# Reordering the opening of the manual schedule: first squares, weight loads and splits around the shared "g" slots

A Trainium2 kernel in Tile, reviewed for correctness before it was run.

## The reference

~~~python
import jax, jax.numpy as jnp
from jax import lax
import numpy as np
D_MODEL = 1024
BATCH = 1
SEQ = 256
DEPTH = 1
DEC_BATCH = 1
DEC_SEQ = 2048
PAST_LEN = 128
GRID_W = 64
WIN_ROWS = 8
WIN_COLS = 16
NA_HEADS = 8
NA_HEAD_DIM = D_MODEL // 16
NA_WIDTH = NA_HEADS * NA_HEAD_DIM
F_GROUPS = 8
F_GROUP_DIM = D_MODEL // 16
F_WIDTH = F_GROUPS * F_GROUP_DIM
MIX_WIDTH = NA_WIDTH + F_WIDTH
IN_WIDTH = 4 * NA_WIDTH + 2 * F_WIDTH
Q_BLOCK_COLS = 16
N_COL_BLOCKS = GRID_W // Q_BLOCK_COLS
K_SLAB_COLS = 2 * Q_BLOCK_COLS
RMS_EPS = 1e-6
NEG_INF = -1e30
kernel_name = 'hybrid_na_fourier_encoder'
def rms_norm(x, g):
    xf = x.astype(jnp.float32)
    inv = lax.rsqrt(jnp.mean(xf * xf, axis=-1, keepdims=True) + RMS_EPS)
    return (xf * inv * g.astype(jnp.float32)).astype(x.dtype)
def _column_geometry():
    q_cols = np.arange(GRID_W).reshape(N_COL_BLOCKS, Q_BLOCK_COLS)
    win_start = np.clip(q_cols - WIN_COLS // 2, 0, GRID_W - WIN_COLS)
    slab_start = np.clip(np.arange(N_COL_BLOCKS) * Q_BLOCK_COLS - WIN_COLS // 2,
                         0, GRID_W - K_SLAB_COLS)
    slab_cols = slab_start[:, None] + np.arange(K_SLAB_COLS)[None, :]
    kc = slab_cols[:, None, :]
    valid = (kc >= win_start[:, :, None]) & (kc < win_start[:, :, None] + WIN_COLS)
    col_off = np.clip(kc - q_cols[:, :, None] + WIN_COLS - 1, 0, 2 * WIN_COLS - 2)
    return slab_cols, valid, col_off
def neighbourhood_attention(q, k, v, rpb):
    b, s, _ = q.shape
    rows = s // GRID_W
    kr = min(WIN_ROWS, rows)
    slab_cols, valid, col_off = _column_geometry()
    to_grid = lambda t: t.reshape(b, rows, GRID_W, NA_HEADS, NA_HEAD_DIM)
    qg, kg, vg = to_grid(q), to_grid(k), to_grid(v)
    bias_table = rpb.astype(jnp.float32)
    scale = NA_HEAD_DIM ** -0.5
    def one_row(r):
        rs = jnp.clip(r - kr // 2, 0, rows - kr)
        q_row = lax.dynamic_index_in_dim(qg, r, axis=1, keepdims=False)
        q_blk = q_row.reshape(b, N_COL_BLOCKS, Q_BLOCK_COLS, NA_HEADS, NA_HEAD_DIM)
        k_slab = lax.dynamic_slice_in_dim(kg, rs, kr, axis=1)[:, :, slab_cols]
        v_slab = lax.dynamic_slice_in_dim(vg, rs, kr, axis=1)[:, :, slab_cols]
        logits = jnp.einsum('bjqhd,bijkhd->bhjqik', q_blk, k_slab).astype(jnp.float32) * scale
        row_off = rs + jnp.arange(kr) - r + WIN_ROWS - 1
        bias = bias_table[:, row_off[None, None, :, None], col_off[:, :, None, :]]
        logits = jnp.where(valid[:, :, None, :], logits + bias, NEG_INF)
        shp = logits.shape
        p = jax.nn.softmax(logits.reshape(shp[:4] + (kr * K_SLAB_COLS,)), axis=-1).reshape(shp)
        out = jnp.einsum('bhjqik,bijkhd->bjqhd', p.astype(v.dtype), v_slab)
        return out.reshape(b, GRID_W, NA_WIDTH)
    out = lax.map(one_row, jnp.arange(rows))
    return jnp.swapaxes(out, 0, 1).reshape(b, s, NA_WIDTH)
def fourier_mix(u, w_f, b_f):
    b, s, _ = u.shape
    ug = u.astype(jnp.float32).reshape(b, s, F_GROUPS, F_GROUP_DIM)
    spec = jnp.fft.fft2(ug, axes=(1, 3), norm='ortho')
    mixed = spec.real.reshape(b, s, F_WIDTH).astype(u.dtype)
    return mixed @ w_f + b_f
def encoder_layer(x, w_in, rpb, w_fourier, b_fourier, g_pre, g_na, g_f, w_out, g_post):
    h = rms_norm(x, g_pre)
    proj = h @ w_in
    q, k, v, z_a, u_f, z_f = jnp.split(
        proj, [NA_WIDTH, 2 * NA_WIDTH, 3 * NA_WIDTH, 4 * NA_WIDTH, 4 * NA_WIDTH + F_WIDTH], axis=-1)
    y_a = neighbourhood_attention(q, k, v, rpb)
    y_f = fourier_mix(u_f, w_fourier, b_fourier)
    mixed = jnp.concatenate([rms_norm(y_a, g_na) * jax.nn.silu(z_a),
                             rms_norm(y_f, g_f) * jax.nn.silu(z_f)], axis=-1)
    out = mixed @ w_out
    return x + rms_norm(out, g_post)
def setup_inputs(seed: int = 0) -> dict:
    key = jax.random.key(seed)
    ks = jax.random.split(key, 12)
    f32 = jnp.float32
    nrm = lambda k, shp: jax.random.normal(k, shp, f32)
    return {
        'x_prompt': nrm(ks[0], (BATCH, SEQ, D_MODEL)),
        'x_sample': nrm(ks[1], (DEC_BATCH, DEC_SEQ, D_MODEL)),
        'w_in': nrm(ks[2], (DEPTH, D_MODEL, IN_WIDTH)) * D_MODEL ** -0.5,
        'rpb': nrm(ks[3], (DEPTH, NA_HEADS, 2 * WIN_ROWS - 1, 2 * WIN_COLS - 1)) * 0.5,
        'w_fourier': nrm(ks[4], (DEPTH, F_WIDTH, F_WIDTH)) * F_WIDTH ** -0.5,
        'b_fourier': nrm(ks[5], (DEPTH, F_WIDTH)) * 0.01,
        'g_pre': 1.0 + 0.1 * nrm(ks[6], (DEPTH, D_MODEL)),
        'g_na': 1.0 + 0.1 * nrm(ks[7], (DEPTH, NA_WIDTH)),
        'g_f': 1.0 + 0.1 * nrm(ks[8], (DEPTH, F_WIDTH)),
        'w_out': nrm(ks[9], (DEPTH, MIX_WIDTH, D_MODEL)) * MIX_WIDTH ** -0.5,
        'g_post': 1.0 + 0.1 * nrm(ks[10], (DEPTH, D_MODEL)),
    }
def reference(x_prompt, x_sample, w_in, rpb, w_fourier, b_fourier, g_pre, g_na, g_f, w_out, g_post):
    y_prompt = x_prompt
    y_sample = x_sample
    for l in range(DEPTH):
        y_prompt = encoder_layer(y_prompt, w_in[l], rpb[l], w_fourier[l], b_fourier[l],
                                 g_pre[l], g_na[l], g_f[l], w_out[l], g_post[l])
        y_sample = encoder_layer(y_sample, w_in[l], rpb[l], w_fourier[l], b_fourier[l],
                                 g_pre[l], g_na[l], g_f[l], w_out[l], g_post[l])
    return (y_prompt, y_sample)
_drawn_inputs = setup_inputs
def setup_inputs(seed=0):
    import zlib
    import numpy as np
    out = dict(_drawn_inputs(seed))
    spreads = {}
    factors = {'b_fourier': 7.811}
    for name, (base, spread) in spreads.items():
        noise = np.random.default_rng([zlib.crc32(name.encode()), seed]).standard_normal(out[name].shape)
        drawn = base * np.exp(spread * noise) if base else spread * noise
        out[name] = __import__('jax').numpy.asarray(drawn.astype(out[name].dtype))
    for name, factor in factors.items():
        out[name] = (out[name] * factor).astype(out[name].dtype)
    return out
~~~

## The kernel before

This version deadlocked:

~~~text
DeadlockException: Deadlock detected!
Tile xl_168 (needed by I-170, InstTensorTensor from kernel.py::244) is waiting for a slot of tag 'g' of pool 'gp' (bufs=13); all of that tag's slots are held by wr_157, wr_159, xh_121, xh_139, xh_152, xh_167, xl_122, xl_140, xl_153, xr_110, xr_116, xr_132, xr_145.
If the tiles on a line above must be live at the same time, raise bufs= for their tag or give some of them another tag.
  line 1273, in kernel: with tile.TileContext(nc) as tc:
~~~

Parts that the change does not touch are left out, as marked.

~~~python
from collections import deque
from contextlib import ExitStack
import numpy as np
import concourse.bacc as bacc
import concourse.bass as bass
import concourse.tile as tile
from concourse import mybir
from concourse.bass_utils import run_bass_kernel_spmd
F32 = mybir.dt.float32
F32R = mybir.dt.float32r
AF = mybir.ActivationFunctionType
ALU = mybir.AluOpType
PSUM = bass.MemoryType.PSUM
DRAM = bass.MemoryType.DRAM
TP, TS = 256, 2048
T = TP + TS
D = 1024
KC = 8
NA = 512
EPS = 1e-6
BIG = 1e30
NCOL = 1154
NG = 13
NK = 21
ORDER = [0, 1, 8, 2, 3, 4, 5, 6, 7]
LAG = 2
FS = 2
YS = 0
FN = 4
YB = 3
FR = 8
FR0 = 7
AS = 8
XP = range(5, 16, 2)
AR = 24
WS0 = 1
PB = 2
WB = 2
EB = 3
MEND = 59
SQ = 288
MJ = 0
SJ = 1
LASTN = 3
TD = 6
MAN = {mybir.EngineType.Activation, mybir.EngineType.DVE, mybir.EngineType.Pool, mybir.EngineType.SP}
# ... lines 47 to 160 left out
def build(tc, A, O):
# ... lines 162 to 164 left out
    cst = es.enter_context(tc.tile_pool(name="cst", bufs=1))
    dr = es.enter_context(tc.tile_pool(name="dr", bufs=1, space=DRAM))
    qD = dr.tile([4, 128, T], F32, name="qD")
    kD = dr.tile([4, 128, T], F32, name="kD")
    vD = dr.tile([2, 36, 32, 512], F32, name="vD")
    zD = dr.tile([2, 512, T], F32, name="zD")
    ZD = dr.tile([128, 16, 512], F32, name="ZD")
    uD = dr.tile([TP, 512], F32, name="uD")
    oD = dr.tile([T, D], F32, name="oD")
    yD = dr.tile([2, 4, 128, T], F32, name="yD")
    woD = dr.tile([2, 2, 4, 128, D], F32, name="woD")
    ident = cst.tile([128, 128], F32, name="ident")
    ones = cst.tile([128, 1], F32, name="ones")
    nc.vector.memset(ones, 1.0)
    epst = cst.tile([128, 1], F32, name="epst")
    nc.vector.memset(epst, EPS)
    gpre = cst.tile([128, KC], F32, name="gpre")
    gmix = cst.tile([128, KC], F32, name="gmix")
    bfs = cst.tile([128, 4], F32, name="bfs")
    invt = cst.tile([128, 18], F32, name="invt")
    invf = cst.tile([128, 18], F32, name="invf")
    inva = cst.tile([128, 18], F32, name="inva")
    dnyq = cst.tile([128, 2], F32, name="dnyq")
    cm = cst.tile([128, 2, 40], F32, name="cm")
    rmask = cst.tile([128, 11], F32, name="rmask")
    pf = ExitStack()
    gp = es.enter_context(tc.tile_pool(name="gp", bufs=NG))
    ph = ExitStack()
    hp = ph.enter_context(tc.tile_pool(name="hp", bufs=1))
    st = ph.enter_context(tc.tile_pool(name="st", bufs=2))
    ps = es.enter_context(tc.tile_pool(name="ps", bufs=3, space=PSUM))
    mmc = [0]
    def mmt(n):
        x = mmc[0] % 5 > 2
        mmc[0] += 1
        return ps.tile([128, n], F32, tag="t" if x else "a", name="mm", bufs=2 if x else 3)
    inv_all = hp.tile([128, T], F32, name="inv_all")
    onesq = hp.tile([128, 128], F32, name="onesq")
    nc.gpsimd.memset(onesq, 1.0)
    def gt(shape, dtype, name):
        return gp.tile(shape, dtype, tag="g", name=name)
    def load(shape, src, name):
        t = gt(shape, F32, name)
        nc.sync.dma_start(t, src)
        return t
    US = [128, 2, 512]
    BS = [128, KC, 128]
    W = {"v": [], "u": []}
    wt = []
    wn = [0]
    def chunk():
        if wn[0] % 3 == 0:
            wt.append(hp.tile([128, 3, 512], F32R, tag="k6", name="wc", bufs=NK))
        wn[0] += 1
        return wt[-1][:, (wn[0] - 1) % 3]
    def split_w(m, src, ks=range(2)):
        for k in ks:
            h, l = chunk(), chunk()
            g = gpre[:, len(W[m]):len(W[m]) + 1]
            nc.scalar.activation(h, src[:, k], AF.Copy, scale=g)
            nc.vector.scalar_tensor_tensor(out=l, in0=src[:, k], scalar=g, in1=h.bitcast(F32),
                                           op0=ALU.mult, op1=ALU.subtract)
            W[m].append((h, l))
    def fold_u(raw):
        t = gt(US, F32, "uc")
        gj = raw.rearrange("p k (g j) -> p k g j", j=64)
        hgs = t.rearrange("p k (h g s) -> p k h g s", h=2, s=32)
        for k in range(2):
            nc.scalar.copy(hgs[:, k, :, :, 0], gj[:, k, :, ::32].rearrange("p g h -> p h g"))
        for h, op in ((0, ALU.add), (1, ALU.subtract)):
            nc.gpsimd.tensor_tensor(out=hgs[:, :, h, :, 1:], in0=gj[:, :, :, 1:32], in1=gj[:, :, :, 63:32:-1], op=op)
        return t
    def xload(c):
        xs[c] = load(BS, A["xt"][c] if c < 2 else A["xs"][c - 2], "xr")
    def x_split(c, ks=slice(0, 8)):
        if c not in xh:
            xh[c] = gt(BS, F32R, "xh"), gt(BS, F32R, "xl")
        h, l = xh[c][0][:, ks], xh[c][1][:, ks]
        nc.scalar.copy(h, xs[c][:, ks])
        (nc.gpsimd if c in XP else nc.vector).tensor_tensor(out=l, in0=xs[c][:, ks], in1=h.bitcast(F32),
                                                            op=ALU.subtract)
    def x_square(c):
        xr = xs.pop(c)
        nc.scalar.activation(xr, xr, AF.Square)
        if c % 2 == 0:
            sqs_[c] = st.tile([128, 256], F32, tag="sq", name="sq")
        nc.vector.tensor_reduce(out=sqs_[c - c % 2][:, c % 2 * 128:c % 2 * 128 + 128],
                                in_=xr.rearrange("p k t -> p t k"), axis=mybir.AxisListType.X, op=ALU.add)
    def stats(c):
        p = ps.tile([128, 256], F32, tag="c", name="pst", bufs=1)
        nc.tensor.matmul(p, onesq, sqs_.pop(c), start=True, stop=True)
        s, y, t = [st.tile([128, 256], F32, tag="r" + x, name="r" + x, bufs=1) for x in "syt"]
        nc.vector.tensor_scalar(s, p, 1.0 / D, EPS, ALU.mult, ALU.add)
        nc.scalar.activation(y, s, AF.Sqrt)
        nc.vector.reciprocal(y, y)
        newton(nc, y, s, t)
        nc.vector.tensor_tensor(out=y, in0=y, in1=t, op=ALU.mult)
        for x in range(2):
            yx = y[:, 128 * x:128 * x + 128]
            nc.vector.tensor_tensor_reduce(out=t[:, 128 * x:128 * x + 128], in0=yx, in1=ident, scale=1.0, scalar=0.0,
                                           op0=ALU.mult, op1=ALU.add, accum_out=invt[:, c + x:c + x + 1])
            if c:
                nc.scalar.copy(inv_all[:, TP:].rearrange("p (a b x n) -> p n b a x", b=2, x=8, n=16)[:, c + x - 2],
                               yx.rearrange("p (b a x) -> p b a x", b=2, x=8))
        if c == 0:
            nc.scalar.copy(inv_all[:, :TP], y)
    def p_mm(m, c, kps):
        if (m, c) not in acc:
            acc[m, c] = mmt(512)
        xh_, xl_ = xh[c]
        for kk in range(2 * kps[0], 2 * kps[-1] + 2):
            mm3(nc, acc[m, c], xh_[:, kk], xl_[:, kk], W[m][kk][0], W[m][kk][1], kk == 0, kk == KC - 1)
    def v_out(c):
        o = st.tile([128, 512], F32, tag="f", name="vo", bufs=3)
        nc.scalar.activation(o, acc.pop(("v", c)), AF.Copy, scale=invt[:, c:c + 1])
        if c < 2:
            nc.sync.dma_start(vD[c, :4].rearrange("r c e -> (r c) e"), o)
        else:
            nc.sync.dma_start(vD[:, 4:].rearrange("b r (h n) e -> n b (r h) e", n=16)[c - 2], o)
    pend = []
    def u_stage1(n2, uh, ul):
        pz = ps.tile([128, 512], F32, tag="b", name="pz", bufs=2)
        mm3(nc, pz, f1h, f1l, uh, ul, True, True)
        z = st.tile([128, 512], F32, tag="f", name="z", bufs=3)
        nc.vector.tensor_copy(z, pz)
        nc.sync.dma_start(ZD[:, n2, :], z)
    def u_out(g):
        p = acc.pop(("u", g))
        if pend:
            u_stage1(*pend.pop())
        if g < 2:
            o = st.tile([128, 512], F32, tag="f", name="uo", bufs=3)
            nc.scalar.activation(o, p, AF.Copy, scale=invt[:, g:g + 1])
            nc.sync.dma_start(uD[g * 128:g * 128 + 128, :], o)
            return
        uh = st.tile([128, 512], F32R, tag="e", name="uh", bufs=6)
        nc.scalar.activation(uh, p, AF.Copy, scale=invt[:, g:g + 1])
        ul = st.tile([128, 512], F32R, tag="e", name="ul", bufs=6)
        nc.vector.scalar_tensor_tensor(out=ul, in0=p, scalar=invt[:, g:g + 1], in1=uh.bitcast(F32),
                                       op0=ALU.mult, op1=ALU.subtract)
        pend.append((g - 2, uh, ul))
    NX = ((0, 0), (0, 1), (1, 0), (1, 1))
    bop = {}
    nx = {}
    def n_load(sg):
        for kh, b in NX:
            nx[kh, b] = hp.tile([128, 4, 384], F32, tag="k6", name="nx", bufs=NK)
            nc.sync.dma_start(nx[kh, b], A["xq"][sg, kh, b])
    def n_scale(sg, kh, b, k):
        v = nx[kh, b][:, k].rearrange("p (a j) -> p a j", a=3)
        iv = inv_all[:, 768 * sg:768 * sg + 768].rearrange("p (a b j) -> p b a j", a=3, b=2)[:, b]
        g = gpre[:, 4 * kh + k:4 * kh + k + 1]
        nc.vector.scalar_tensor_tensor(out=v, in0=v, scalar=g, in1=iv, op0=ALU.mult, op1=ALU.mult)
    def n_diff(x):
        T2 = lambda o, i, j, op: nc.gpsimd.tensor_tensor(out=o, in0=i, in1=j, op=op)
        if x == 0:
            nx["t3"] = hp.tile([128, 4, 384], F32, tag="k6", name="nt", bufs=NK)
            T2(nx["t3"], nx[1, 1], nx[0, 1], ALU.subtract)
            T2(nx[0, 1], nx[0, 1], nx[0, 0], ALU.subtract)
        elif x == 1:
            T2(nx[0, 0], nx["t3"], nx[0, 0], ALU.add)
        else:
            T2(nx[1, 0], nx[0, 0], nx[1, 0], ALU.subtract)
    BSRC = ((0, 0), (1, 0), (0, 0), "t3", (0, 1), (1, 1), (1, 0))
    def b_split(j):
        h, l = [hp.tile([128, 4, 384], F32R, tag="k6", name="x" + x, bufs=NK) for x in "hl"]
        src = nx[BSRC[j]]
        nc.scalar.copy(h, src)
        nc.vector.tensor_tensor(out=l, in0=src, in1=h.bitcast(F32), op=ALU.subtract)
        bnew[j] = h, l
        if j in (0, 1):
            n_diff(j + 1)
    ASRC = ((0, 0), (0, 1), 1, 2, 0, 3, (1, 1))
    def w_load(i):
        wr[i] = [load(BS, A["wz"][2 * (i % 8) + x], "wr") for x in range(2)]
    def w_sums(i):
        h = lambda f, k: wr[i][f][:, 4 * k:4 * k + 4]
        o = [gt([128, 2, 4, 128], F32R, "ws") for x in range(4)]
        r = [x[:, 1].bitcast(F32) for x in o]
        T2 = lambda o, i, j, op: nc.gpsimd.tensor_tensor(out=o, in0=i, in1=j, op=op)
        T2(r[0], h(1, 0), h(1, 1), ALU.add)
        T2(r[1], r[0], h(0, 0), ALU.subtract)
        T2(r[2], h(0, 0), h(1, 0), ALU.subtract)
        T2(r[3], h(0, 1), r[1], ALU.subtract)
        wo[i] = o
    def a_split(i, j):
        x = ASRC[j]
        if type(x) is tuple:
            o = gt([128, 2, 4, 128], F32R, "wa")
            src = wr[i][x[0]][:, 4 * x[1]:4 * x[1] + 4]
        else:
            o = wo[i][x]
            src = o[:, 1].bitcast(F32)
        if i % 8 < 6:
            nc.scalar.copy(o[:, 0], src)
            nc.vector.tensor_tensor(out=o[:, 1], in0=src, in1=o[:, 0].bitcast(F32), op=ALU.subtract)
        else:
            nc.scalar.activation(o[:, 0], src, AF.Copy, scale=-0.125)
            nc.vector.scalar_tensor_tensor(out=o[:, 1], in0=src, scalar=-0.125, in1=o[:, 0].bitcast(F32),
                                           op0=ALU.mult, op1=ALU.subtract)
        aop[i, j] = o
    bnew, aop, wr, wo = {}, {}, {}, {}
    man = ExitStack()
    man.enter_context(tc.manual_schedule(engines=MAN))
    warm = cst.tile([128, 1], F32, name="warm")
    nc.scalar.activation(warm, ones, AF.Sqrt)
    f1 = st.tile([128, 128], F32, name="f1", bufs=1)
    f1h = st.tile([128, 128], F32R, name="f1h", bufs=1)
    f1l = st.tile([128, 128], F32R, name="f1l", bufs=1)
    sqs_, acc, xs, xh = {}, {}, {}, {}
    raw = {0: gt(US, F32, "wr")}
    nc.sync.dma_start(raw[0][:, 0], A["wv"][0][:, 0])
    nc.sync.dma_start(gpre, A["gpre"])
    xs[0] = gt(BS, F32, "xr")
    nc.sync.dma_start(xs[0][:, :4], A["xt"][0][:, :4])
    nc.sync.dma_start(raw[0][:, 1], A["wv"][0][:, 1])
    nc.sync.dma_start(xs[0][:, 4:], A["xt"][0][:, 4:])
    raw[1] = load(US, A["wv"][1], "wr")
    xload(1)
    split_w("v", raw[0][:, 0:1], (0,))
    x_split(0, slice(0, 4))
    split_w("v", raw[0][:, 1:2], (0,))
    x_split(0, slice(4, 8))
    raw[2] = load(US, A["wv"][2], "wr")
    xload(2)
    split_w("v", raw[1])
    x_split(1)
    raw[3] = load(US, A["wv"][3], "wr")
    xload(3)
    split_w("v", raw[2])
    x_split(2)
    nc.sync.dma_start(ident, A["ident"])
    for x in range(2):
        raw[4 + x] = load(US, A["wu"][x], "wr")
    split_w("v", raw[3])
    x_split(3)
    for c, kps in ((0, (0, 1)), (1, (0, 1)), (0, (2,)), (1, (2,)), (2, (0, 1, 2)), (0, (3,)), (1, (3,)), (2, (3,)),
                   (3, range(4))):
        p_mm("v", c, kps)
    for c in range(2):
        x_square(c)
    raw[6] = load(US, A["wu"][2], "wr")
    nc.sync.dma_start(f1, A["f1"])
    split_w("u", fold_u(raw[4]))
    raw[7] = load(US, A["wu"][3], "wr")
    stats(0)
    split_w("u", fold_u(raw[5]))
    for c in range(2):
        v_out(c)
    for c in range(2, 4):
        x_square(c)
    xload(4)
    split_w("u", fold_u(raw[6]))
    stats(2)
    split_w("u", fold_u(raw[7]))
    for c in range(2, 4):
        v_out(c)
    nc.scalar.copy(f1h, f1)
    nc.vector.tensor_tensor(out=f1l, in0=f1, in1=f1h.bitcast(F32), op=ALU.subtract)
    x_split(4)
    x_square(4)
    for c in range(5, 8):
        xload(c)
    for kps in (0, 1), (2,), (3,):
        for c in range(4):
            p_mm("u", c, kps)
    x_split(5)
    x_square(5)
    for c in range(4):
        u_out(c)
    for c in range(4, 18):
        if c < 15:
            x_split(c + 2)
            x_square(c + 2)
        if c == 14:
            x_split(17)
            x_square(17)
        if c + 4 < 18:
            xload(c + 4)
        p_mm("v", c, range(4))
        if c % 2 == 0 and c < 14:
            stats(c)
        if c in (14, 15):
            if c == 14:
                stats(14)
            else:
                stats(16)
        v_out(c)
        if c == 5:
            for t, n in ((gmix, "gmix"), (bfs, "bf"), (dnyq, "dnyq"), (rmask, "rmask")):
                nc.sync.dma_start(t, A[n])
            nc.sync.dma_start(cm, A["cmask"].rearrange("p (b x) -> p b x", b=2))
        if c == 12:
            n_load(0)
        if c == 13:
            w_load(0)
        if c == 15:
            w_sums(0)
            w_load(1)
        if c in (15, 16):
            for kh, b in NX[2 * (c - 15):2 * (c - 15) + 2]:
                for k in range(4):
                    n_scale(0, kh, b, k)
        if c == 16:
            n_diff(0)
            for j in range(3):
                a_split(0, j)
            b_split(0)
        if c == 17:
            for j in range(3, 7):
                a_split(0, j)
            b_split(1)
        p_mm("u", c, range(4))
        u_out(c)
    for j in range(2, 7):
        b_split(j)
    man.close()
    for i in range(24):
        sg, pr = divmod(i, 8)
        kind, blk = divmod(2 * pr, 4)
        if pr == 0:
            bop = dict(bnew)
        o = [st.tile([128, 768], F32, tag="f", name="f", bufs=3) for x in range(2)]
        uu = {}
        def e_(name):
            uu[name] = st.tile([128, 384], F32, tag="e", name=name, bufs=6)
            return uu[name]
        def dst(f, b):
            if kind % 2 == 0:
                return o[f].rearrange("p (x b c) -> p b x c", b=2, c=32)[:, b]
            if kind == 1:
                return o[f].rearrange("p (a b j) -> p b a j", b=2, j=128)[:, b]
            return o[f].rearrange("p (a b r c) -> p b a r c", b=2, r=4, c=32)[:, b, :, :, ::-1]
        def src(a):
            if kind % 2 == 0:
                return a.rearrange("p (x c) -> p x c", c=32)
            if kind == 1:
                return a.rearrange("p (a j) -> p a j", j=128)
            return a.rearrange("p (a r c) -> p a r c", r=4, c=32)
        def comb(f, b, u, p, op=ALU.add):
            nc.vector.tensor_tensor(out=dst(f, b), in0=src(uu[u]), in1=src(p), op=op)
        def store(f):
            if kind < 2:
                global_silu[0] = nc.scalar.activation(o[f], o[f], AF.Silu)
                nc.sync.dma_start(zD[kind, (blk + f) * 128:(blk + f) * 128 + 128, 768 * sg:768 * sg + 768], o[f])
            else:
                nc.sync.dma_start((kD if kind == 2 else qD)[blk + f, :, 768 * sg:768 * sg + 768], o[f])
        global_silu = [None]
        for j in range(7):
            if i < 23:
                if j == 0:
                    w_sums(i + 1)
                a_split(i + 1, j)
            if j == 3 and i < 22:
                w_load(i + 2)
            if sg < 2:
                if pr == 3 and j == 4:
                    n_load(sg + 1)
                x = 7 * (pr - 4) + j
                if 0 <= x < 16:
                    n_scale(sg + 1, *NX[x // 4], x % 4)
                if x == 16:
                    n_diff(0)
                if x == 19:
                    b_split(0)
                if pr == 7 and j:
                    b_split(j)
            if j == 5 and i < 16:
                hf, c = divmod(i // 2, 4)
                if i % 2 == 0:
                    wraw = load([128, D], A["wo"][hf, c], "wr")
                else:
                    g = gmix[:, hf * 4 + c:hf * 4 + c + 1]
                    oh = gt([128, D], F32R, "wh")
                    nc.scalar.activation(oh, wraw, AF.Copy, scale=g)
                    ol = gt([128, D], F32R, "wl")
                    nc.vector.scalar_tensor_tensor(out=ol, in0=wraw, scalar=g, in1=oh.bitcast(F32), op0=ALU.mult,
                                                   op1=ALU.subtract)
                    nc.sync.dma_start(woD[hf, 0, c], oh.bitcast(F32))
                    nc.sync.dma_start(woD[hf, 1, c], ol.bitcast(F32))
            p = mmt(512)[:, :384]
            at = aop.pop((i, j))
            bh, bl = bop[j]
            for k in range(4):
                mm3(nc, p, at[:, 0, k], at[:, 1, k], bh[:, k], bl[:, k], k == 0, k == 3)
            if j == 1 and pend:
                u_stage1(*pend.pop())
            if j == 0:
                nc.scalar.copy(e_("s1"), p)
            elif j == 1:
                comb(0, 0, "s1", p)
            elif j < 4:
                u = uu["s1" if j == 2 else "u2"]
                nc.vector.tensor_tensor(out=e_("u%d" % j), in0=u, in1=p, op=ALU.add)
            elif j == 4:
                nc.vector.tensor_tensor(out=e_("u4"), in0=uu["u2"], in1=p, op=ALU.add)
                comb(1, 1, "u3", p)
            elif j == 5:
                comb(0, 1, "u4", p)
                store(0)
            else:
                comb(1, 0, "u3", p, ALU.subtract)
                store(1)
        if kind < 2:
            silu = global_silu[0]
    with tc.issue_after(silu.ins):
        nc.scalar.preload_act_table_set("natural_log_exp_and_others")
    def load_z(gq):
        r = []
        for j in range(2):
            z = gt([128, 2, 512], F32, "zg")
            for i in range(2):
                g8 = (gq * 4 + 2 * j + i) * 8
                nc.sync.dma_start(z[:, i, :], ZD[g8:g8 + 8].rearrange("o n c -> (o n) c"))
            r += [z[:, 0, :], z[:, 1, :]]
        return r
    def load_d(j):
        return load([128, 8, 128], A["d2"][:, 8 * j:8 * j + 8, :], "d2")
    zgs = [load_z(0)]
    d2 = [load_d(0)]
    zgs.append(load_z(1))
    d2.append(load_d(1))
    ph.close()
    kp = es.enter_context(tc.tile_pool(name="kp", bufs=2, side="right"))
    tp = es.enter_context(tc.tile_pool(name="tp", bufs=1, side="right"))
    jl = es.enter_context(tc.tile_pool(name="jl", bufs=3, side="right"))
    pq_ = ExitStack()
    sqp = pq_.enter_context(tc.tile_pool(name="sqp", bufs=1, side="right"))
    sqs = sqp.tile([128, T], F32, name="sqs")
    ab = pf.enter_context(tc.tile_pool(name="ab", bufs=1))
    ptb = [ps.tile([128, 512], F32, tag="t", name="ptb", bufs=2) for i in range(2)]
    for x in ptb:
        nc.vector.memset(x, 0.0)
    pg = ExitStack()
    sm = pg.enter_context(tc.tile_pool(name="smF", bufs=1))
    f256 = sm.tile([128, 2, 258], F32, name="f256")
    nc.sync.dma_start(f256, A["f256"])
    up = sm.tile([128, 2, 512], F32, name="up")
    nc.sync.dma_start(up, uD.rearrange("(t p) c -> p t c", p=128))
    cs2 = sm.tile([128, 2, 64], F32, name="cs2")
    nc.sync.dma_start(cs2, A["cs"])
    c32 = sm.tile([128, 4, 96], F32, name="c32")
    nc.sync.dma_start(c32, A["c32"])
    wf = sm.tile([128, 4, 512], F32, name="wf")
    nc.sync.dma_start(wf, A["wf"])
    AB = []
    for m in range(2):
        AB.append([ab.tile([128, 2, NCOL], F32R, name=f"ab{x}{m}") for x in "hl"])
    a32 = ab.tile([96, NCOL], F32R, name="a32")
    AC = [[x[:, c % 2] for x in AB[c // 2]] for c in range(4)]
# ... lines 615 to 630 left out
    def stage2(gq, zg, c):
# ... lines 632 to 634 left out
        p = ps.tile([np_, 4, 64], F32, tag="c" if x else "b", name="pab", bufs=1 if x else 2)
# ... lines 636 to 639 left out
        if gq == 0:
            p = ps.tile([np_, 1], F32, tag="a", name="pny")
            dft(p, c, [(zg[0], dnyq[:, m:m + 1])])
            split_ab(c, lambda a: a[:, 1024:1025], p)
        if gq == 2:
            p = ps.tile([np_, 129], F32, tag="a", name="pup")
            dft(p, c, [(up[:, t], f256[:, t, 129 * m:129 * m + 129]) for t in range(2)])
            split_ab(c, lambda a: a[:, 1025:1154], p)
    PQ = []
    w32 = ab.tile([96, 512], F32R, name="w32")
    def pq(m):
        h = gt([128, 2, 512], F32R, "pqh")
        l = gt([128, 2, 512], F32R, "pql")
        for c in range(2):
            p = ps.tile([128, 512], F32, tag="a", name="ppq")
# ... lines 655 to 658 left out
    def pq32():
        p = ps.tile([96, 512], F32, tag="a", name="ppq")
# ... lines 661 to 674 left out
    KQ = T // 4
    def load_k(pr):
        kh = kp.tile([128, T], F32R, tag="kh", name="kh")
        kl = kp.tile([128, T], F32R, tag="kl", name="kl")
# ... lines 679 to 687 left out
    def load_t(pr):
        tt = tp.tile([128, 2, 2, 480], F32, tag="tt", name="tt")
# ... lines 690 to 699 left out
    def get_v(pr, key):
        if (pr, key) not in vmain:
            t = jl.tile([128, 2, 128], F32, tag="vm", name="vm", bufs=6)
# ... lines 703 to 723 left out
    def prep(g):
# ... lines 725 to 727 left out
        qh = jl.tile([128, 256], F32R, tag="qh", name="qh", bufs=3)
        ql = jl.tile([128, 256], F32R, tag="ql", name="ql", bufs=3)
# ... lines 730 to 732 left out
        ve = jl.tile([88, 2, 128], F32, tag="ve", name="ve", bufs=3)
# ... lines 734 to 737 left out
        za = jl.tile([128, 256], F32, tag="za", name="za", bufs=3)
# ... lines 739 to 744 left out
    U = [units_of(pr) for pr in range(4)]
# ... lines 746 to 751 left out
    tin = tp.tile([128, 2, 2, 440], F32, tag="ti", name="ti")
# ... lines 753 to 768 left out
    sm = pg.enter_context(tc.tile_pool(name="smY", bufs=2))
    sqy = pq_.enter_context(tc.tile_pool(name="sqy", bufs=1, side="right"))
    y0 = sqy.tile([128, 2, 4, 128], F32, name="y0")
    fn = []
    for e in range(4):
        Y = sqy.tile([128, T], F32, tag="Y", name="Y", bufs=2)
        for ti in (2, 0, 1):
            n = 386 if ti == 2 else 384
            cs = slice(384 * ti, 384 * ti + n)
            p1 = ps.tile([128, 512], F32, tag="a", name="py1")
            p2 = ps.tile([128, 512], F32, tag="b", name="py2", bufs=2)
# ... lines 780 to 786 left out
            t1 = sm.tile([128, 386], F32, tag="t1", name="t1", bufs=3)
# ... lines 788 to 818 left out
            if e == 3 and ti == 2:
                sq = sm.tile([128, SQ], F32, tag="sqf", name="sqf", bufs=2)
# ... lines 821 to 828 left out
            if e == 3 and ti == 1:
                p = ps.tile([128, 18], F32, tag="c", name="pfn", bufs=1)
# ... lines 831 to 835 left out
        for i in range(T // SQ):
# ... lines 837 to 839 left out
            elif e < 3:
                sq = sm.tile([128, SQ], F32, tag="sqf", name="sqf", bufs=2)
# ... lines 842 to 849 left out
    jp = pt.enter_context(tc.tile_pool(name="jp", bufs=2))
    sm = pt.enter_context(tc.tile_pool(name="smA", bufs=2))
    ysq = sm.tile([128, T], F32, name="ysq", bufs=1)
    def wo_rhs(half, x, c, n):
        return wo1[n][c][:, x] if half else WO[x][:, c, n * 512:n * 512 + 512]
    gpb = sm.tile([128, D], F32, name="gpb", bufs=1)
    def f_norm(j):
        if j == 0:
            fn.append(ps.tile([128, 18], F32, tag="a", name="pfn", bufs=3))
# ... lines 859 to 868 left out
    def ys_load(d):
# ... lines 870 to 872 left out
        if half and t == 0:
            d["raw"], d["z"] = y0[:, 0], y0[:, 1]
            return
        d["raw"] = sm.tile([128, 4, 128], F32, tag="yr", name="yr")
        nc.sync.dma_start(d["raw"][:, :n], yD[half, :n, :, ts].rearrange("c p t -> p c t"))
        if half:
            d["z"] = sm.tile([128, 4, 128], F32, tag="yz", name="yz", bufs=1)
            nc.sync.dma_start(d["z"], zD[0, :, ts].rearrange("(c p) t -> p c t", p=128))
    def ys_mul(d):
        if d["half"] and d["t"]:
            nc.gpsimd.tensor_tensor(out=d["raw"], in0=d["raw"], in1=d["z"], op=ALU.mult)
    def ys_split(d):
        n = 4 if d["half"] else 3
        h = sm.tile([128, 4, 128], F32R, tag="yh", name="yh")
        l = sm.tile([128, 4, 128], F32R, tag="yl", name="yl")
        d["h"], d["l"] = h, l
        nc.scalar.copy(h[:, :n], d["raw"][:, :n])
        nc.vector.tensor_tensor(out=l[:, :n], in0=d["raw"][:, :n], in1=h[:, :n].bitcast(F32), op=ALU.subtract)
        if "last" in d:
            ys_last(d)
# ... lines 893 to 915 left out
    def a_norm(rb):
        p = ps.tile([128, 128], F32, tag="c", name="pna", bufs=1)
# ... lines 918 to 925 left out
    def a_evac(d, n, p):
        t = d["t"]
        tr = slice(t * 128, t * 128 + 128)
        if n == 0:
            d["sa"] = sm.tile([128, 6], F32, tag="sa", name="sa")
# ... lines 931 to 934 left out
        jk = sm.tile([128, 512], F32, tag="jk", name="jk", bufs=1)
# ... lines 936 to 945 left out
    def last_piece(d):
# ... lines 947 to 949 left out
        V = nc.vector
        for q in range(2):
            p = ps.tile([128, 256], F32, tag="a", name="pl", bufs=3)
# ... lines 953 to 962 left out
            jk = sm.tile([128, 512], F32, tag="jk", name="jk", bufs=1)
# ... lines 964 to 968 left out
        r = sm.tile([128, 4], F32, tag="sr", name="sr", bufs=1)
# ... lines 970 to 1000 left out
    def rsq_ops(dst, ssum, n, scale, add):
        V = nc.vector
        c = {}
        def first():
            for x in ("l", "y", "s", "t"):
                c[x] = sm.tile([128, n], F32, tag="d%s%d" % (x, n), name="d" + x)
# ... lines 1007 to 1027 left out
    def fill(k):
        while k > 0:
            if not cur:
# ... lines 1031 to 1051 left out
                cur.append([d, n, 0, ps.tile([128, 512], F32, tag="a" if x else "b", name="po", bufs=3 if x else 2)])
# ... lines 1053 to 1085 left out
    def scores(u):
# ... lines 1087 to 1090 left out
        sp = [ps.tile([128, 440], F32, tag="a", name="s", bufs=3) for h in range(2)]
# ... lines 1092 to 1098 left out
        w = jp.tile([128, 2, 440], F32, tag="w", name="w", bufs=WB)
        m = jp.tile([128, 8], F32, tag="m", name="m", bufs=4)
# ... lines 1101 to 1108 left out
    def soft(u):
# ... lines 1110 to 1113 left out
        e = jp.tile([128, 2, 440], F32, tag="e", name="e", bufs=EB)
# ... lines 1115 to 1130 left out
    def transp(u):
        ch = chunks(u["g"])
        n = len(ch) * 128
        o = jp.tile([128, 2, 512], F32, tag="pt", name="pt", bufs=PB)
# ... lines 1135 to 1143 left out
    def pv(u):
        g, b, pr = u["g"], u["b"], u["pr"]
        p = ps.tile([128, 128], F32, tag="c", name="pv", bufs=1)
# ... lines 1147 to 1156 left out
        if b == 0:
            g["y"] = jp.tile([128, 256], F32, tag="y", name="y", bufs=YB)
# ... lines 1159 to 1163 left out
        else:
            sq = jp.tile([128, 4, 32], F32, tag="sqa", name="sqa", bufs=2)
# ... lines 1166 to 1177 left out
    UU = [dict(pr=pr, g=g, b=b) for pr in range(4) for g, b in U[pr]]
    NU = len(UU) // 4
    WO = []
    KK = {0: knext}
    TT, TI = {0: ttn}, {0: tin}
    sq3 = sqy.tile([128, T], F32, tag="Y", name="sq3", bufs=2)
    for s in range(len(UU) + LAG + 2):
# ... lines 1185 to 1209 left out
        if s == 3 * NU - 8:
            wp = pt.enter_context(tc.tile_pool(name="wp", bufs=1, side="right"))
            WO.extend(wp.tile([128, 4, D], F32R, name="w0%d" % x) for x in range(2))
# ... lines 1213 to 1250 left out
        if 0 < pr < 4 and i in (1, 2, 3, 4):
            if i == 1:
                TI[pr] = tp.tile([128, 2, 2, 440], F32, tag="ti", name="ti")
# ... lines 1254 to 1266 left out
def kernel(**inputs):
    arrays = {**layout({k: np.asarray(v) for k, v in inputs.items()}), **constants()}
    nc = bacc.Bacc("TRN2", target_bir_lowering=False, num_devices=1, dynamic_dma_scratch_size=1024)
    A = {k: nc.dram_tensor(k, v.shape, mybir.dt.from_np(v.dtype), kind="ExternalInput").ap()
         for k, v in arrays.items()}
    O = {"yo": nc.dram_tensor("yo", (T, D), F32, kind="ExternalOutput").ap()}
# ... lines 1273 to 1278 left out
~~~

## The change

The opening phase keeps x chunks, their high and low halves and raw weight tiles in one 13-slot tag under a manual engine order. The change squares and reduces chunks 0 and 1 right after the last v-weight split. Their raw tiles then return their slots before the first two u-weight loads and the split of chunk 3. The matmul order and all arithmetic stay as they were.

~~~diff
--- before.py
+++ after.py
@@ -393,17 +393,17 @@
     xload(3)
     split_w("v", raw[2])
     x_split(2)
     nc.sync.dma_start(ident, A["ident"])
+    split_w("v", raw[3])
+    for c in range(2):
+        x_square(c)
     for x in range(2):
         raw[4 + x] = load(US, A["wu"][x], "wr")
-    split_w("v", raw[3])
     x_split(3)
     for c, kps in ((0, (0, 1)), (1, (0, 1)), (0, (2,)), (1, (2,)), (2, (0, 1, 2)), (0, (3,)), (1, (3,)), (2, (3,)),
                    (3, range(4))):
         p_mm("v", c, kps)
-    for c in range(2):
-        x_square(c)
     raw[6] = load(US, A["wu"][2], "wr")
     nc.sync.dma_start(f1, A["f1"])
     split_w("u", fold_u(raw[4]))
     raw[7] = load(US, A["wu"][3], "wr")
~~~

## The check

The check is the build for the chip, then a run in the instruction-level simulator with its race detector on. The run must end, and the outputs must be finite and agree with the reference within bounds. The ways it can end:

A. it passes
B. a data race: two accesses to the same memory (SBUF, PSUM or DRAM) that nothing orders, a PSUM bank conflict among them
C. a semaphore race: a wait that different increments can meet, or an increment or clear that is not ordered with a wait and can change what the wait sees
D. deadlock or hang: instructions wait on each other for ever, whether the build finds the cycle, the simulator stops, or the run times out
E. NaN or inf turns up in an output or on the way
F. wrong values: finite, but they differ from the reference by more than the check allows
G. a read of memory that was never written or still holds another tile's data, or an access out of bounds
H. the build refuses the kernel: no space, an operand or instruction that the hardware rules do not allow, or a check of the builder such as low-precision accumulation
I. the chip stops the program with an error

## The review, before the run

**Area of risk.** The change only reorders code, and the earlier version ran out of slots of tag `g` (`NG = 13`). The question is whether the new order fits. `MAN` fixes program order on Activation, DVE, Pool and SP, so a later instruction on those engines cannot run early to free a slot.

**Calibration.** The old message lists xr0–3, xh0–3, xl0–2 and two `wr` tiles, which is 13, with xl3 as the 14th. Counting live tiles in code order reproduces this exactly, so the same count can be carried through the new order.

**New order, tag `g`:**
- wr0, xr0, wr1, xr1, xh0, xl0, wr2, xr2: at most 8 live. wr0 is finished after its second `split_w`.
- After `split_w("v", raw[1])`, `x_split(1)`, wr3, xr3, `split_w("v", raw[2])` and `x_split(2)`, the live tiles are xr0–3, xh0–2, xl0–2 and wr3. That is 11, or 12 while wr2 drains.
- `split_w("v", raw[3])` frees wr3, leaving 10.
- `x_square(0)` and `x_square(1)` each run Square on ACT, then a reduce on DVE. Neither needs a new `g` slot, and xr0 and xr1 are freed, leaving 8.
- The loads of raw[4] and raw[5] make 10.
- `x_split(3)` adds xh3 and xl3, making 12. The reported deadlock is cured.
- `raw[6] = load(US, A["wu"][2], "wr")` makes 13. The tag is full.
- `split_w("u", fold_u(raw[4]))` calls `t = gt(US, F32, "uc")`, whose first write is `nc.scalar.copy(hgs[...])`. This is the 14th tile.

**Can any of the 13 be released before `uc` is written?**
- xh0–3 and xl0–3 (8 tiles) are still read by the later `p_mm("u", c, kps)`. Those matmuls need `W["u"]`, which needs `uc`.
- xr2 and xr3 (2 tiles) are freed only by `x_square(2)` and `x_square(3)`. These follow `stats(0)`, the fold of raw[5] and `v_out`. Their Square is on ACT, behind the blocked `uc` copy.
- wr4 is read by this same fold. Its release needs the Pool add and subtract into `uc`.
- wr5 and wr6 are released by later folds, behind the same ACT copy.

No tile can be released, so the cycle closes. wr6 cannot step aside for `uc`, because tiles of one tag take slots in the order in which the code first writes them, and the raw[6] load comes first. The SP queue has nothing else to hold that load back. The old text had the same full set at this point, but it stopped at xl3 and never reached it. Moving the squares freed two slots, while the stretch up to `uc` needs room for a 14th tile. Squaring chunk 2 before the fold, or loading raw[6] after it, would give that room.

**Checked and safe:**
- Squaring in place: `x_split(0)` and `x_split(1)` read xr0 and xr1 earlier in the code, and Tile orders the write after those reads.
- `sqs_`: chunks 0 and 1 share one `sq` tile in disjoint halves, with `bufs=2`. `stats(0)` reads it after both reduces.
- `k6` slots: 32 chunks of v and u weights take 11 of 21.
- PSUM: v accumulators 0–3 take three "a" and one "t". `stats` uses "c". The u accumulators that take "a" slots wait for `v_out`, which comes earlier on ACT.
- `ident` is loaded before `stats` reads it.
- Numerics, shapes and dtypes are untouched by the move.

**Least trusted place:** the `uc` tile in `fold_u(raw[4])`, straight after the raw[6] load. The build should raise the slot deadlock there.

Chances: A 3%, B 0.5%, C 0.5%, D 94%, E 0.3%, F 0.5%, G 0.4%, H 0.7%, I 0.1%.

Forecast: D

## The result

The version deadlocked.

~~~text
DeadlockException: Deadlock detected!
Tile uc_279 (needed by I-282, InstTensorTensor from kernel.py::235) is waiting for a slot of tag 'g' of pool 'gp' (bufs=13); all of that tag's slots are held by wr_168, wr_170, wr_276, xh_121, xh_139, xh_152, xh_172, xl_122, xl_140, xl_153, xl_173, xr_132, xr_145.
If the tiles on a line above must be live at the same time, raise bufs= for their tag or give some of them another tag.
  line 1273, in kernel: with tile.TileContext(nc) as tc:
~~~

## The repair

A later version passed the same check. Against the failing version:

~~~diff
--- before.py
+++ after.py
@@ -328,47 +328,45 @@
     BSRC = ((0, 0), (1, 0), (0, 0), "t3", (0, 1), (1, 1), (1, 0))
     def b_split(j):
         h, l = [hp.tile([128, 4, 384], F32R, tag="k6", name="x" + x, bufs=NK) for x in "hl"]
         src = nx[BSRC[j]]
         nc.scalar.copy(h, src)
         nc.vector.tensor_tensor(out=l, in0=src, in1=h.bitcast(F32), op=ALU.subtract)
         bnew[j] = h, l
         if j in (0, 1):
             n_diff(j + 1)
-    ASRC = ((0, 0), (0, 1), 1, 2, 0, 3, (1, 1))
+    ASRC = ((0, 0), (0, 1), 1, (1, 0), 0, (0, 1), (1, 1))
     def w_load(i):
         wr[i] = [load(BS, A["wz"][2 * (i % 8) + x], "wr") for x in range(2)]
-    def w_sums(i):
+    def w_sums(i, last=False):
         h = lambda f, k: wr[i][f][:, 4 * k:4 * k + 4]
-        o = [gt([128, 2, 4, 128], F32R, "ws") for x in range(4)]
-        r = [x[:, 1].bitcast(F32) for x in o]
         T2 = lambda o, i, j, op: nc.gpsimd.tensor_tensor(out=o, in0=i, in1=j, op=op)
-        T2(r[0], h(1, 0), h(1, 1), ALU.add)
-        T2(r[1], r[0], h(0, 0), ALU.subtract)
-        T2(r[2], h(0, 0), h(1, 0), ALU.subtract)
-        T2(r[3], h(0, 1), r[1], ALU.subtract)
-        wo[i] = o
+        if last:
+            T2(h(0, 1), h(0, 1), wo[i][:, 1], ALU.subtract)
+            return
+        wo[i] = gt([128, 2, 4, 128], F32, "ws")
+        T2(wo[i][:, 0], h(1, 0), h(1, 1), ALU.add)
+        T2(wo[i][:, 1], wo[i][:, 0], h(0, 0), ALU.subtract)
+        T2(h(1, 0), h(0, 0), h(1, 0), ALU.subtract)
     def a_split(i, j):
         x = ASRC[j]
-        if type(x) is tuple:
-            o = gt([128, 2, 4, 128], F32R, "wa")
-            src = wr[i][x[0]][:, 4 * x[1]:4 * x[1] + 4]
-        else:
-            o = wo[i][x]
-            src = o[:, 1].bitcast(F32)
+        o = gt([128, 2, 4, 128], F32R, "wa")
+        src = wr[i][x[0]][:, 4 * x[1]:4 * x[1] + 4] if type(x) is tuple else wo[i][:, x]
         if i % 8 < 6:
             nc.scalar.copy(o[:, 0], src)
             nc.vector.tensor_tensor(out=o[:, 1], in0=src, in1=o[:, 0].bitcast(F32), op=ALU.subtract)
         else:
             nc.scalar.activation(o[:, 0], src, AF.Copy, scale=-0.125)
             nc.vector.scalar_tensor_tensor(out=o[:, 1], in0=src, scalar=-0.125, in1=o[:, 0].bitcast(F32),
                                            op0=ALU.mult, op1=ALU.subtract)
         aop[i, j] = o
+        if j == 1:
+            w_sums(i, True)
     bnew, aop, wr, wo = {}, {}, {}, {}
     man = ExitStack()
     man.enter_context(tc.manual_schedule(engines=MAN))
     warm = cst.tile([128, 1], F32, name="warm")
     nc.scalar.activation(warm, ones, AF.Sqrt)
     f1 = st.tile([128, 128], F32, name="f1", bufs=1)
     f1h = st.tile([128, 128], F32R, name="f1h", bufs=1)
     f1l = st.tile([128, 128], F32R, name="f1l", bufs=1)
     sqs_, acc, xs, xh = {}, {}, {}, {}
@@ -397,28 +395,28 @@
     split_w("v", raw[3])
     for c in range(2):
         x_square(c)
     for x in range(2):
         raw[4 + x] = load(US, A["wu"][x], "wr")
     x_split(3)
     for c, kps in ((0, (0, 1)), (1, (0, 1)), (0, (2,)), (1, (2,)), (2, (0, 1, 2)), (0, (3,)), (1, (3,)), (2, (3,)),
                    (3, range(4))):
         p_mm("v", c, kps)
+    for c in range(2, 4):
+        x_square(c)
     raw[6] = load(US, A["wu"][2], "wr")
     nc.sync.dma_start(f1, A["f1"])
     split_w("u", fold_u(raw[4]))
     raw[7] = load(US, A["wu"][3], "wr")
     stats(0)
     split_w("u", fold_u(raw[5]))
     for c in range(2):
         v_out(c)
-    for c in range(2, 4):
-        x_square(c)
     xload(4)
     split_w("u", fold_u(raw[6]))
     stats(2)
     split_w("u", fold_u(raw[7]))
     for c in range(2, 4):
         v_out(c)
     nc.scalar.copy(f1h, f1)
     nc.vector.tensor_tensor(out=f1l, in0=f1, in1=f1h.bitcast(F32), op=ALU.subtract)
     x_split(4)
~~~

## Which parts matter

Each of these was run through the same check:

- only the part of the repair at lines 337 to 357 (from `ASRC = ((0, 0), (0, 1), 1, 2, 0, 3, (1, 1))`) of the failing version: deadlocked, as before
- the repair without its part at lines 366 to 366 (from `bnew, aop, wr, wo = {}, {}, {}, {}`) of the failing version: gave wrong values ("output 0 (1, 256, 1024): relative error 4.972e-01 (under 2e-2 is asked for); farthest at (0, 103, 486): 4.359654426574707 for -0.9668432474136353 / output 1 (1, 2048, 1024): relative error 5.102e-01 (under 2e-2 is asked for); farthest at (0, 1840, 511): -4.613428115844727 for 1.1879209280014038")

## Why

**The fault.** The failing text needs a 14th slot of tag `g` (`NG = 13`) at a point where nothing that holds one can let go.

The change moved `x_square` of chunks 0 and 1 ahead of the loads of raw[4] and raw[5]. That freed xr0 and xr1, so xh3 and xl3 found room and the earlier deadlock at `xl_168` was gone. After `x_split(3)` twelve tiles are live: xh0–3, xl0–3, xr2, xr3, and the raw tiles 4 and 5. `raw[6] = load(US, A["wu"][2], "wr")` is the thirteenth.

Next comes `split_w("u", fold_u(raw[4]))`, whose `t = gt(US, F32, "uc")` is the fourteenth. The message lists exactly this set: four xh, four xl, two xr (`xr_132`, `xr_145`) and three wr, with `uc_279` waiting.

**Why no holder moves.** In code order all thirteen holders take their slots before `uc`, and the operations that would free them all come later.
- xr2 and xr3 wait for `for c in range(2, 4): x_square(c)`, which stands after two folds. Its Square is on Activation, which is in `MAN`, behind the `nc.scalar.copy` calls that write `uc`.
- raw[4] is freed only once the fold that writes `uc` has read it. raw[5] and raw[6] are freed by later folds.
- The xh and xl tiles wait for `p_mm("u", c, kps)`, which needs `W["u"]`, built from `uc`.

So `uc` waits for tiles whose release waits for `uc`. The message names the `InstTensorTensor` at line 235, the Pool operation of `fold_u`. The Activation copies that precede it in the code write the same tile and need the same slot. Why the Pool operation was the one reported is not shown.

**The repair.** The moved loop
`for c in range(2, 4): x_square(c)`
now stands before the raw[6] load. With xr2 and xr3 gone, eight split tiles and three raw tiles make 11, and `uc` is the twelfth. At the second fold raw[4] and the first `uc` have gone and raw[7] has come, which is 12 again. Tag `sq` has two slots, enough for both pairs of squares. This orders the releases before the demand, so it is a cure and silences nothing.

**The other lines.** The rewrite of `ASRC`, `w_sums` and `a_split` (lines 337 to 357) alone still deadlocked, so it does not remove this fault.

The insertion at line 366, `if j == 1: w_sums(i, True)`, belongs to that rewrite. Without it the repair got as far as outputs, so there was no deadlock, but the values were wrong. The new `ASRC` reads `(0, 1)` for operand 5 and expects `h(0, 1)` to have had `wo[i][:, 1]` subtracted in place. In the failing version `T2(r[3], h(0, 1), r[1], ALU.subtract)` did that work, so this wrong value is not a second fault of the failing text.

**Not settled.** The move of `x_square` alone was not run. By the count it clears this deadlock. Whether the old four-tile `w_sums` would meet another slot shortage later is not shown.

## On a chip

The build stops, so no program reaches the chip. If the same circular waits were emitted they would never be satisfied, and the Trainium skill's page "Debugging Trainium Hangs" names unsatisfiable dependencies or semaphore waits as a cause of hangs. That the waits are circular rests on the code and the tool message.

## The review in hindsight

The review was right, and the count decided it: "`raw[6] = load(US, A["wu"][2], "wr")` makes 13", then `uc` as the 14th, with a reason why each of the 13 stays. The tool lists the same set. Starting from the old message and reproducing its 13 holders made the count trustworthy.

Two points remain. "Squaring chunk 2 before the fold, or loading raw[6] after it, would give that room" is right for the first `uc` in both halves, but by the count the second half does not carry to the next fold. With raw[6] merely loaded after the first fold, the `raw[7]` load still precedes `fold_u(raw[5])`. Eight split tiles, xr2, xr3 and raw tiles 5 to 7 again make 13, so the second `uc` would be the 14th (not run). The suggestion was not carried one fold further.

The review also named the `nc.scalar.copy`, the first write in code order, as the blocked instruction. The tool names the Pool `InstTensorTensor` of the same `fold_u`. The tile and the cycle are the same.

## What to carry to other kernels

When a slot deadlock is cured by moving a release earlier, go on counting live tiles past the old stop: the next allocation of the same tag may be one too many. For each holder at the peak, find the operation that frees it, and check whether it stands behind the waiter on an engine with fixed order or depends on the waiter's output. Count a proposed cure through the following trips as well, since moving one load later can shift the same shortage to the next use.
